# A change to a kernel

A Trainium2 kernel in raw Bass. Each change is traced through the code before it is run; then its result is given, and at the end why.

## The inputs

From the reference program:

~~~python
D_MODEL = 2048
BATCH = 1
SEQ = 512
DEPTH = 1
N_MEM = 256
MEM_HEADS = 4
MEM_HEAD_DIM = 128
MEM_WIDTH = MEM_HEADS * MEM_HEAD_DIM
MLA_HEADS = 8
QK_NOPE = 128
QK_ROPE = 64
V_HEAD = 128
Q_LORA = 512
KV_LORA = 512
ROPE_THETA = 10000.0
MAX_POS_OFFSET = 4096
Q_BLOCK = 128
MLA_WIDTH = MLA_HEADS * V_HEAD
LRU_WIDTH = 1024
LRU_BLOCKS = 8
LRU_BLOCK_DIM = LRU_WIDTH // LRU_BLOCKS
CONV_WIDTH = 4
CONV_PAD_LEFT = 2
LRU_C = 8.0
MIX_WIDTH = MLA_WIDTH + LRU_WIDTH
SPLIT_CQ = Q_LORA
SPLIT_CKV = SPLIT_CQ + KV_LORA
SPLIT_KPE = SPLIT_CKV + QK_ROPE
SPLIT_LRUX = SPLIT_KPE + LRU_WIDTH
IN_WIDTH = SPLIT_LRUX + LRU_WIDTH
PEER_HEADS = 8
N_KEYS = 128
N_EXPERTS = N_KEYS * N_KEYS
PEER_QUERY = 256
PEER_HALF = PEER_QUERY // 2
PEER_TOPK = 16
TOKEN_BLOCK = 128
DN_ALPHA = (2.0 * DEPTH) ** 0.25
DN_BETA = (8.0 * DEPTH) ** -0.25
LN_EPS = 1e-5
RMS_EPS = 1e-6
kernel_name = "hybrid_mla_rglru_peer_encoder"
~~~

The reference program's inputs, by name, type and shape:

~~~text
x: float32 [1, 512, 2048]
mem: float32 [1, 256, 2048]
positions: int32 [1, 512]
in_ln_g: float32 [2048]
in_ln_b: float32 [2048]
w_in: float32 [1, 2048, 3136]
q_norm_g: float32 [1, 512]
w_uq: float32 [1, 512, 1536]
kv_norm_g: float32 [1, 512]
w_ukv: float32 [1, 512, 2048]
conv_w: float32 [1, 4, 1024]
conv_b: float32 [1, 1024]
lru_wa: float32 [1, 2, 8, 128, 128]
lru_ba: float32 [1, 2, 1024]
lru_wx: float32 [1, 2, 8, 128, 128]
lru_bx: float32 [1, 2, 1024]
lru_lambda: float32 [1, 2, 1024]
attn_out_g: float32 [1, 1024]
lru_out_g: float32 [1, 1024]
w_out: float32 [1, 2048, 2048]
ln1_g: float32 [1, 2048]
ln1_b: float32 [1, 2048]
w_mq: float32 [1, 2048, 512]
w_mk: float32 [1, 2048, 512]
w_mv: float32 [1, 2048, 512]
w_mo: float32 [1, 512, 2048]
ln2_g: float32 [1, 2048]
ln2_b: float32 [1, 2048]
w_pq: float32 [1, 2048, 2048]
sub_keys1: float32 [1, 128, 128]
sub_keys2: float32 [1, 128, 128]
peer_u: float32 [1, 16384, 2048]
peer_v: float32 [1, 16384, 2048]
ln3_g: float32 [1, 2048]
ln3_b: float32 [1, 2048]
~~~

## The kernel

This version passes the check below. Parts that the changes do not touch are left out, as marked.

~~~python
import math
from contextlib import ExitStack
import numpy as np
import concourse.bass as bass
from concourse import mybir
F32 = mybir.dt.float32
I32 = mybir.dt.int32
U32 = mybir.dt.uint32
ALU = mybir.AluOpType
ACT = mybir.ActivationFunctionType
AX = mybir.AxisListType.X
P = 128
D = 2048
S = 512
NB = S // P
KT = D // P
MEM = 256
MH = 4
HEADS = 8
NOPE = 128
ROPE = 64
LORA = 512
LW = 1024
NL = LW // P
PH = 8
NK = 128
TOPK = 16
HK = PH * TOPK
HALVES = 2 * PH
CQ, CKV, KPE, LRUX = 512, 1024, 1088, 2112
ALPHA = 2.0 ** 0.25
LN_EPS = 1e-5
RMS_EPS = 1e-6
ATT_SCALE = (NOPE + ROPE) ** -0.5
MEM_SCALE = 128.0 ** -0.5
TW = 1024
NW = 8
BANK = 512
ARENA = 53 * 1000
C_CONVW, C_CONVB, C_BA, C_BX, C_LAM, C_QG, C_KVG, C_AG, C_LG, C_FREQ, C_SIGN = 0, 32, 40, 56, 72, 88, 92, 96, 104, 112, 113
NCOL = 114
TWO_PI_A = 6.28125
TWO_PI_B = float(np.float32(round((2 * math.pi - TWO_PI_A) * 2 ** 20) / 2 ** 20))
TWO_PI_C = float(2 * math.pi - TWO_PI_A - TWO_PI_B)
ROUND = 12582912.0
QUAD = [0, 1, 2, 3]
PE_ORDER = ([f"x1T{q}" for q in QUAD] + ["q", "qT", "sc", "pT", "pv"] + [f"wo{c}" for c in QUAD]
            + [f"x2T{q}" for q in QUAD]
            + ["pq0", "pq1", "pqT0", "pq2", "key0", "pqT1", "pq3", "key1", "pqT2", "key2", "pqT3", "key3"])
TILES_AT = {"q": 8, "wo0": 10, "wo1": 12, "wo2": 14, "wo3": 16, "pq0": 24, "pq1": 32, "pq2": 40, "pq3": 48}
PE_STEPS = [n for n in PE_ORDER if n not in TILES_AT]
ACT_STEPS = (["xs"] + [f"x1T{q}" for q in QUAD] + ["q", "qT", "exp", "pT", "pv"] + [f"x2T{q}" for q in QUAD]
             + ["keep", "pq0", "pq1", "pqT0", "pq2", "key0", "pqT1", "pq3", "key1", "pqT2", "key2", "pqT3", "key3"])
DVE_STEPS = ["max", "prob"] + [f"wo{c}" for c in QUAD] + ["x2"]
PE_AT = {n: k + 1 for k, n in enumerate(PE_STEPS)}
ACT_AT = {n: k + 1 for k, n in enumerate(ACT_STEPS)}
DVE_AT = {n: k + 1 for k, n in enumerate(DVE_STEPS)}
DB = 2
DT = DB * P
ET = 4
GROUPS = P // ET
JG = (NB - DB) * HK // 4
JB = HK // 4
TG = 32
JE, JM, JD = 4, 4, 6
J0 = JE * (NB - 1) + JM
STEPS = [[0, 1], [2], [3, 4], [5]]
assert J0 + JD * GROUPS // 4 == JG
HC = PH // 4
CH = HC * TOPK
class InOrder:
    def __init__(self, eng, sem):
        self.eng, self.sem, self.base, self.k, self.outer = eng, sem, 0, 0, []
    def __call__(self, ins, tick=None):
        ins.then_inc(self.sem, 1)
        self.k += 1
        self.eng.wait_ge(self.sem, self.base + self.k)
        if tick is not None:
            self.eng.sem_inc(tick, 1)
    def enter(self, i, per):
        self.outer.append((self.base + self.k, per))
        self.base, self.k = self.base + self.k + i * per, 0
    def leave(self, count):
        start, per = self.outer.pop()
        assert self.k == per, (self.k, per)
        self.base, self.k = start + count * per, 0
def build(nc, x, memT, pos, cols_d, w_once, w_block, wq_pairs, lru_w, keysT, gains, peer_u, peer_v, peer_ut,
          gates_d, out):
    N_ONCE = w_once.shape[0]
    N_BLOCK = w_block.shape[0]
    DENSE0 = N_ONCE + NB * N_BLOCK
    with ExitStack() as ctx:
        def sem(name):
            return ctx.enter_context(nc.semaphore(name))
        base = nc.sbuf_base
        arena = ctx.enter_context(nc.sbuf_tensor("arena", [P, ARENA], F32))
        at0 = [0]
        at_of = {}
        def place(name, cols, at=None, dt=F32):
            at = at0[0] if at is None else at
            at0[0] = at + cols
            at_of[name] = at
            assert at + cols <= ARENA
            v = arena[:, at:at + cols]
            return v if dt == F32 else v.bitcast(dt)
        X = place("X", NB * D, 0)
        A = place("A", KT * S, 8192)
        KN, V = A[:, 0:4096], A[:, 4096:8192]
        U_RING = A
        Y = place("Y", KT * S, 16384)
        MEMT = Y[:, 0:KT * MEM]
        V_RING = Y
        W = place("W", NW * TW, 24576)
        KM = place("KM", MH * MEM, 32768)
        VM = place("VM", 2 * 512, 33792)
        WD = [place(f"wd{e}", ET * DT, 32768 + e * ET * DT) for e in range(2)]
        C = place("C", 8 * S, 34816)
        GAIN_G, GAIN_B = C[:, 0:D], C[:, D:2 * D]
        GAIN1_G, GAIN1_B = A[:, 0:D], A[:, D:2 * D]
        at0[0] = 38912
        COLS = place("cols", NCOL)
        IDENT = place("ident", P)
        ONES = place("ones", P)
        KEYS = place("keys", 2 * NK)
        IOTA = place("iota", NK)
        C4 = place("c4", 16)
        SM = place("small", 256)
        IU = [place(f"iu{e}", 4, dt=I32) for e in range(2)]
        IV = [place(f"iv{e}", 4, dt=I32) for e in range(2)]
        DOT = [place(f"dot{e}", 4) for e in range(2)]
        GEL = [place(f"gel{e}", 4) for e in range(2)]
        AV = [place(f"act{e}", 4) for e in range(2)]
        SC = at0[0]
        COS, SINS, KR = (place(n, S) for n in ("cos", "sins", "kr"))
        RS = place("rs", S)
        SQ = [place(f"sq{e}", S) for e in range(2)]
        TMP, TMP2 = place("tmp", S), place("tmp2", S)
        SC2 = at0[0]
        LX = [place(f"lx{e}", S + 4) for e in range(2)]
        XC1 = [place(f"xc{e}", S) for e in range(2)]
        LWT = [place(f"lw{e}", 4 * P) for e in range(2)]
        R_ = [place(f"r{d}", S) for d in range(2)]
        I_ = [place(f"i{d}", S) for d in range(2)]
        D_ = [place(f"d{d}", S) for d in range(2)]
        H_ = [place(f"h{d}", S) for d in range(2)]
        at0[0] = SC2
        WQ = place("wq", 2048)
        QN = [place(f"qn{e}", S) for e in range(2)]
        QR = place("qr", S)
        PM = [place(f"pm{e}", S) for e in range(2)]
        PT = place("pt", 4 * S)
        VH = [place(f"vh{e}", 4 * P) for e in range(2)]
        at0[0] = SC
        XC = place("xc", D)
        XT = place("xT", D)
        PR, PRT = place("pr", 1024), place("prT", 1024)
        QB = [PR[:, e * 512:(e + 1) * 512] for e in range(2)]
        QT, OT = PRT[:, 0:512], PRT[:, 512:1024]
        SK = [place(f"key scores{e}", 512) for e in range(2)]
        CAND = place("cand", CH * TOPK)
        EQ = CAND
        TV = place("top values", 2 * CH)
        TI = place("top index", 2 * CH, dt=U32)
        TIF = place("top index as float", 2 * CH)
        CP = place("chosen places", CH, dt=U32)
        CA = place("first part", CH, dt=U32)
        CB = place("second part", CH, dt=U32)
        CAF, CBF = place("caf", CH), place("cbf", CH)
        S1, S2 = place("s1", CH), place("s2", CH)
        CV, GATE = place("chosen sums", HK), place("gate", HK)
# ... lines 171 to 173 left out
        ACC = place("acc", D)
        XT2 = place("xT dense", DB * D, SC)
        TB = arena[:, at_of["first keys"]:at_of["first keys"] + 3 * DT]
        WS = [place("ws0", NK * TG, 34816), place("ws1", NK * TG, at_of["pr"])]
        assert at0[0] <= at_of["idx"]
        OH = [place(f"one-hot{e}", 4 * 2 * NK, 32768 + e * 1024) for e in range(2)]
        at0[0] = at_of["pr"]
        G = [place(f"g{e}", ET * DT) for e in range(2)]
        GL = place("gelu", ET * DT)
        STATS, MV, RSTD, NEWTON = SM[:, 0:24], SM[:, 24:26], SM[:, 26:27], SM[:, 27:28]
        MX, NMX, RSUM, RINV = SM[:, 32:36], SM[:, 36:40], SM[:, 40:44], SM[:, 44:48]
        LM = [SM[:, 64 + 16 * k:80 + 16 * k] for k in range(6)]
        GS, GR = SM[:, 48:56], SM[:, 56:64]
        MX2 = [SM[:, 160 + 8 * e:161 + 8 * e] for e in range(2)]
        NM2 = [SM[:, 161 + 8 * e:162 + 8 * e] for e in range(2)]
        RSM2 = [SM[:, 162 + 8 * e:163 + 8 * e] for e in range(2)]
        RI2 = [SM[:, 163 + 8 * e:164 + 8 * e] for e in range(2)]
        ps = ctx.enter_context(nc.psum_tensor("ps", [P, 8, BANK], F32))
        def bank(k, n=BANK):
            return ps[:, k, 0:n]
        def col(k):
            return COLS[:, k:k + 1]
# ... lines 196 to 204 left out
        w_used = sem("w_used")
# ... lines 206 to 215 left out
        rms_sq, rms_mm, rms_done = sem("rms_sq"), sem("rms_mm"), sem("rms_done")
# ... lines 217 to 220 left out
        s_mm, nmx_done, exp_done, p_done = sem("s_mm"), sem("nmx_done"), sem("exp_done"), sem("p_done")
        t_mm, pt_ev, pv_mm, o_ev, vh_done = sem("t_mm"), sem("pt_ev"), sem("pv_mm"), sem("o_ev"), sem("vh_done")
# ... lines 223 to 237 left out
        dve_done, dve_tick, act_tick = sem("dve_done"), sem("dve_tick"), sem("act_tick")
# ... lines 239 to 271 left out
            def ring(k, before, src, split=False):
                s = (DENSE0 + k) % NW
                dst = W[:, s * TW:(s + 1) * TW]
                if split:
                    dst = dst.rearrange("p (t n) -> p t n", t=2)
                sp.wait_ge(w_used, before + (k - NW + 1))
                sp.dma_start(dst, src).then_inc(w_full[s], 16)
            def load_u(g, before):
                for k in range(NW):
                    ring(k, before, peer_ut[bass.ds(g * NW + k, 1), :, :].rearrange("t p n -> p (t n)"))
            def load_v(g, before):
                for k in range(NW):
                    c, m = k // 2, k % 2
                    ring(k, before, v_tiles[bass.ds(g * ET + 2 * m, 2), :, c * 512:(c + 1) * 512
                                            ].rearrange("t p n -> p t n"), True)
            def load_gates(g, par):
                sp.dma_start(WD[par].rearrange("p (g n) -> p g n", g=DT // TG),
                             gates_d[:, :, bass.ds(g * (ET * TG), ET * TG)].rearrange("g p n -> p g n")
                             ).then_inc(wd_in[par], 16)
# ... lines 291 to 318 left out
        def _(pool):
            pool.memset(IDENT, 0.0).then_inc(consts_set, 1)
            pool.memset(ONES, 1.0).then_inc(consts_set, 1)
            for e in range(2):
# ... lines 323 to 328 left out
            for n in range(NL):
                if n >= 2:
                    pool.wait_ge(r_mm, n - 1)
                pool.dma_start(LWT[n % 2], lru_w[n]).then_inc(lw_full[n % 2], 16)
            pool.wait_ge(lru_done, NL + 1)
            pool.dma_start(WQ, wq_pairs[0]).then_inc(wq_full, 16)
            pool.wait_ge(kv_ev, 16)
            def copy_v(hp):
                for e in range(2):
                    pool.wait_ge(pv_mm, hp * 2 + (e + 1))
                    pool.sem_inc(pool_tick, 1)
                    pool.tensor_copy(VH[e].rearrange("p (t v) -> p t v", t=4),
                                     V.rearrange("p (t w) -> p t w", t=4)[:, :, bass.ds(hp * 256 + e * P, P)]
                                     ).then_inc(vh_done, 1)
# ... lines 343 to 355 left out
            def index(dst, j, ready, n):
                pool.tensor_copy(dst, IDX4[:, bass.ds(j * 4, 4)]).then_inc(ready, 1)
                pool.wait_ge(ready, n)
                pool.sem_inc(pool_tick, 1)
            def row(ring, table, idx, s, full, free, need):
                pool.wait_ge(free, need)
                pool.sem_inc(pool_tick, 1)
                pool.indirect_dma_start(ring[:, s * D:(s + 1) * D], None, table,
                                        bass.IndirectOffsetOnAxis(ap=idx[:, s:s + 1], axis=0)
                                        ).then_inc(full[s], 16)
            def rows(j, par, last=False):
                if not last:
                    index(IU[1 - par], j + 1, iu_set, j + 2)
                index(IV[par], j, iv_set, j + 1)
                for s in range(4):
                    if not last:
                        row(U_RING, peer_u, IU[1 - par], s, u_full, u_free, j * 4 + (s + 5))
                    row(V_RING, peer_v, IV[par], s, v_full, v_free, j * 4 + (s + 1))
# ... lines 374 to 383 left out
        def _(pe):
            def tile_wait(t, ahead=0):
                pe.wait_ge(w_full[t % NW], ahead * (16 // NW) + 16 * (t // NW + 1))
            def tile(t):
                return W[:, (t % NW) * TW:(t % NW + 1) * TW]
            pe.sem_inc(t_mm, 2)
            pe.sem_inc(pv_mm, 2)
            pe.sem_inc(oh_free, 2)
            pe.wait_ge(mem_in, 16)
            t = 0
            for h in range(MH):
                for half in range(2):
                    tile_wait(t)
                    for k in range(8):
                        kt = half * 8 + k
                        last = pe.matmul(bank(h, MEM), tile(t)[:, k * P:(k + 1) * P], MEMT[:, kt * MEM:(kt + 1) * MEM],
                                         start=(kt == 0), stop=(kt == KT - 1))
# ... lines 401 to 425 left out
            def from_x0(out_ap, t, ahead):
                for half in range(2):
                    tile_wait(t + half, ahead)
                    for k in range(8):
                        kt = half * 8 + k
                        last = pe.matmul(out_ap, tile(t + half)[:, k * P:(k + 1) * P], A[:, kt * S:(kt + 1) * S],
                                         start=(kt == 0), stop=(kt == KT - 1))
                    last.then_inc(w_used, 1)
# ... lines 434 to 446 left out
            t += 8 * (NL // 2)
            pe.wait_ge(xbank_free, NL + 2)
            pe.wait_ge(gbank_free, NL + 2)
            pe.wait_ge(rbank_free, NL + 1)
            with pe.Fori(0, 2) as i:
                for j in range(4):
# ... lines 453 to 457 left out
            t += 4
            def squares(first, count, b):
                for r in range(count):
                    pe.wait_ge(rms_sq, first + r + 1)
                    pe.matmul(bank(b), ONES, SQ[(first + r) % 2], start=(r == 0), stop=(r == count - 1)
                              ).then_inc(rms_mm, 1)
            pe.wait_ge(l2_ev, 8)
            squares(0, 4, 2)
            squares(4, 4, 3)
            pe.wait_ge(rms_done, 1)
            for hh in range(HEADS // 2):
                if hh >= 2:
# ... lines 470 to 476 left out
                t += 1
            pe.wait_ge(rms_done, 2)
            pe.wait_ge(kr_done, 1)
            for half in range(2):
                if half:
                    pe.wait_ge(kv_ev, 12)
                for j in range(2):
                    tile_wait(t)
                    for b in range(NB):
                        for k in range(2):
                            kt = 2 * j + k
                            last = pe.matmul(bank(b), C[:, kt * S + b * P:kt * S + (b + 1) * P],
                                             tile(t)[:, k * 512:(k + 1) * 512], start=(kt == 0), stop=(kt == 3))
                    last.then_inc(w_used, 1)
                    t += 1
            pe.wait_ge(kv_ev, 16)
            with pe.Fori(0, HEADS // 2) as hp:
                pe.wait_ge(wq_full, hp * 16 + 16)
                pe.wait_ge(qr_done, hp + 1)
                pe.wait_ge(o_ev, hp * 2 + 2)
                for part, done in ((2, None), (3, qpe_mm), (0, qn_mm), (1, qn_mm)):
                    for k in range(4):
                        last = pe.matmul(bank(part), WQ[:, part * 512 + k * P:part * 512 + (k + 1) * P],
                                         C[:, (4 + k) * S:(5 + k) * S], start=(k == 0), stop=(k == 3))
                    if done is not None:
                        last.then_inc(done, 1)
                def scores(n):
                    e, qb = n // 4, n % 4
                    pe.wait_ge(exp_done, hp * 8 + (n + 1))
                    if n == 0:
                        pe.wait_ge(qr_done, hp + 2)
                        pe.wait_ge(qn_ev, hp * 2 + 1)
                    if n == 4:
                        pe.wait_ge(qn_ev, hp * 2 + 2)
                    pe.matmul(bank(4 + n % 2), QN[e][:, qb * P:(qb + 1) * P], KN[:, bass.ds(hp * 1024 + e * S, S)],
                              start=True, stop=False)
                    pe.matmul(bank(4 + n % 2), QR[e * 64:(e + 1) * 64, qb * P:(qb + 1) * P],
                              KR[e * 64:(e + 1) * 64, :], start=False, stop=True).then_inc(s_mm, 1)
                def turn(n):
                    pe.wait_ge(p_done, hp * 8 + (n + 1))
                    pe.wait_ge(pt_ev, hp * 8 + (n + 1))
                    for k in range(4):
                        last = pe.transpose(ps[:, 6 + n % 2, k * P:(k + 1) * P], PM[n % 2][:, k * P:(k + 1) * P], IDENT)
                    last.then_inc(t_mm, 1)
                def values(e):
                    pe.wait_ge(pt_ev, hp * 8 + (4 * e + 6))
                    pe.wait_ge(vh_done, hp * 2 + (e + 1))
                    for k in range(4):
                        last = pe.matmul(bank(e), VH[e][:, k * P:(k + 1) * P], PT[:, k * S:(k + 1) * S],
                                         start=(k == 0), stop=(k == 3))
                    last.then_inc(pv_mm, 1)
                pe.wait_ge(qn_ev, hp * 2 + 2)
                scores(0)
                for n in range(1, 8):
                    scores(n)
                    turn(n - 1)
                    if n == 4:
                        values(0)
                turn(7)
                values(1)
            squares(8, 8, 2)
            squares(16, 8, 3)
            pe.wait_ge(rms_done, 4)
            pe.wait_ge(o_ev, HEADS + 2)
            with pe.Fori(0, 2) as i:
                for cc in range(2):
                    pe.wait_ge(o_added, i * 8 + (4 * cc + 4))
                    for j in range(8):
                        tile_wait(t + 8 * cc + j, i * 16)
                        for b in range(NB):
                            for k in range(2):
                                kt = 2 * j + k
                                last = pe.matmul(bank(4 * cc + b), Y[:, kt * S + b * P:kt * S + (b + 1) * P],
                                                 tile(t + 8 * cc + j)[:, k * 512:(k + 1) * 512],
                                                 start=(kt == 0), stop=(kt == KT - 1))
                        last.then_inc(w_used, 1)
            t += 32
            assert t == N_ONCE
            with pe.Fori(0, NB) as b:
                def did(ins, name):
                    ins.then_inc(e_mm, 1)
                    order.append(name)
                def seen(name):
                    pe.wait_ge(e_ev, b * len(ACT_STEPS) + ACT_AT[name])
                def told(name):
                    pe.wait_ge(e_dv, b * len(DVE_STEPS) + DVE_AT[name])
                order = []
                tt = [N_ONCE]
                def wtile():
                    tile_wait(tt[0], b * N_BLOCK)
                    return tile(tt[0])
                def used(ins):
                    ins.then_inc(w_used, 1)
                    tt[0] += 1
                def turned(src, q, name):
                    for k in range(4):
                        kt = 4 * q + k
                        last = pe.transpose(ps[:, 4 + q, k * P:(k + 1) * P], src[:, kt * P:(kt + 1) * P], IDENT)
                    did(last, name)
# ... lines 576 to 653 left out
            def dense_tile(k, before):
                t = DENSE0 + k
                pe.wait_ge(w_full[t % NW], before * (16 // NW) + (16 * (t // NW + 1)))
                return tile(t)
            xt2 = XT2.rearrange("p (b k t) -> p b k t", b=DB, k=KT)
            def all_u(g, par, before):
                pe.wait_ge(gl_done, g * 2 + 2)
                for et in range(ET):
                    for half in range(2):
                        w = dense_tile(2 * et + half, before)
                        for k in range(8):
                            kt = half * 8 + k
                            last = pe.matmul(ps[:, par * 2 + et // 2, (et % 2) * DT:(et % 2 + 1) * DT],
                                             w[:, k * P:(k + 1) * P], xt2[:, :, kt, :],
                                             start=(kt == 0), stop=(kt == KT - 1))
                        last.then_inc(w_used, 1)
            def all_v(g, par, before):
                pe.wait_ge(g_ready, g + 2)
                for c in QUAD:
                    pe.wait_ge(x_added, g * 8 + (2 * c + 2))
                    for m in range(2):
                        w = dense_tile(2 * c + m, before)
                        for tb in range(DB):
                            for t in range(2):
                                et = 2 * m + t
                                last = pe.matmul(bank(4 + (c % 2) * 2 + tb), G[par][:, et * DT + tb * P:et * DT + (tb + 1) * P],
                                                 w[:, t * 512:(t + 1) * 512], start=(et == 0), stop=(et == ET - 1))
                        last.then_inc(w_used, 1)
# ... lines 682 to 714 left out
        def _(act):
            def tick():
                act.sem_inc(act_tick, 1)
            def evict(dst, src):
                return act.activation(dst, src, ACT.Copy)
            act.sem_inc(xbank_free, 2)
            act.sem_inc(gbank_free, 2)
            act.sem_inc(rbank_free, 1)
            act.sem_inc(exp_done, 2)
            act.sem_inc(pt_ev, 2)
            act.sem_inc(o_ev, 2)
            act.sem_inc(gl_done, 4)
            act.sem_inc(ws_ev, 2)
            act.wait_ge(lam_abs, 1)
            act.activation(LM[1], LM[0], ACT.Exp, scale=-1.0).then_inc(lam_exp, 1)
            act.wait_ge(angle, 1)
            act.activation(SINS, RS, ACT.Sin, scale=col(C_SIGN))
            act.activation(COS, COS, ACT.Sin).then_inc(rope_tab, 1)
            for h in range(MH):
# ... lines 734 to 772 left out
            with act.Fori(0, 2) as i:
                for j in range(4):
                    act.wait_ge(w_used, i * 8 + (48 + 2 * j + 2))
                    tick()
                    evict(C[:, bass.ds(i * 2048 + j * S, S)], ps[:, bass.ds(i * 4 + j, 1), :].rearrange("p a n -> p (a n)")
                          ).then_inc(l2_ev, 1)
            def squares(first, count, src):
                for r in range(first, first + count):
                    if r >= 2:
                        act.wait_ge(rms_mm, r - 1)
                    act.activation(SQ[r % 2], src[:, (r - first) * S:(r - first + 1) * S], ACT.Square
                                   ).then_inc(rms_sq, 1)
# ... lines 785 to 787 left out
            for hh in range(HEADS // 2):
                act.wait_ge(w_used, 68 + hh + 1)
                for h in (2 * hh, 2 * hh + 1):
                    evict(KN[:, h * S:(h + 1) * S], bank(4 + h % 4)).then_inc(kv_ev, 1)
            for half in range(2):
                act.wait_ge(w_used, 72 + 2 * half + 2)
                for b in range(NB):
                    evict(V[:, b * 1024 + half * 512:b * 1024 + (half + 1) * 512], bank(b)).then_inc(kv_ev, 1)
            act.wait_ge(lru_done, NL + 1)
            with act.Fori(0, HEADS // 2) as hp:
                for e in range(2):
                    act.wait_ge(qn_mm, hp * 2 + (e + 1))
                    evict(QN[e], bank(e)).then_inc(qn_ev, 1)
                def exp(n):
                    act.wait_ge(nmx_done, hp * 8 + (n + 1))
                    act.wait_ge(t_mm, hp * 8 + (n + 1))
                    act.activation(PM[n % 2], bank(4 + n % 2), ACT.Exp, bias=NM2[n % 2], scale=ATT_SCALE,
                                   accum_out=RSM2[n % 2]).then_inc(exp_done, 1)
                def turned(n):
                    act.wait_ge(t_mm, hp * 8 + (n + 3))
                    if n % 4 == 0:
                        act.wait_ge(pv_mm, hp * 2 + (n // 4 + 2))
                    qb = n % 4
                    evict(PT.rearrange("p (k s) -> p k s", k=4)[:, :, qb * P:(qb + 1) * P],
                          bank(6 + n % 2).rearrange("p (k s) -> p k s", k=4)).then_inc(pt_ev, 1)
                def output(e):
                    act.wait_ge(pv_mm, hp * 2 + (e + 3))
                    tick()
                    evict(Y[:, bass.ds(hp * 1024 + e * S, S)], bank(e)).then_inc(o_ev, 1)
                exp(0)
                for n in range(1, 8):
                    exp(n)
                    if n == 5:
                        output(0)
                    turned(n - 1)
                turned(7)
                output(1)
            act.wait_ge(o_ev, HEADS + 2)
            squares(8, 8, Y)
            squares(16, 8, Y[:, 8 * S:16 * S])
            def gate_exps(n):
                act.wait_ge(top_done, n)
                act.activation(GATE, GATE, ACT.Exp).then_inc(gate_exp, 1)
            def gelu_rows(j, par):
                act.wait_ge(u_free, j * 4 + 8)
                act.wait_ge(act_done, j + 1)
                act.activation(GEL[par], DOT[par], ACT.Gelu).then_inc(gel_done, 1)
            def steps(b, names, between=None):
                def product(name):
                    if name in TILES_AT:
                        act.wait_ge(w_used, b * N_BLOCK + (N_ONCE + TILES_AT[name]))
                    else:
                        act.wait_ge(e_mm, b * len(PE_STEPS) + PE_AT[name])
                for name in names:
# ... lines 842 to 863 left out
                    elif name == "exp":
                        act.wait_ge(e_dv, b * len(DVE_STEPS) + DVE_AT["max"])
                        for h in range(MH):
                            last = act.activation(PR[:, h * MEM:(h + 1) * MEM],
# ... lines 868 to 883 left out
            HEAD = ACT_STEPS[:ACT_AT["qT"]]
            TAIL = ACT_STEPS[ACT_AT["qT"]:]
            steps(0, HEAD)
            steps(0, TAIL)
            act.wait_ge(e_ev, ACT_AT["keep"])
            act.activation(ACC, X[:, 0:D], ACT.Copy, scale=ALPHA).then_inc(acc_ready, 1)
            steps(1, HEAD)
            gate_exps(1)
            gelu_rows(0, 0)
            def with_rows(b, j, after):
                steps(b, TAIL, {"pv": (j + 1, 1), "pq0": (j + 2, 0), "key1": (j + 3, 1)})
                after()
                gelu_rows(j + 4, 0)
                gate_exps(b + 1)
            with act.Fori(0, NB - 2) as i:
                with_rows(i + 1, i * JE, lambda: steps(i + 2, HEAD))
            def dense_tokens():
                for n in range(4 * DB):
                    act.wait_ge(xt_mm, n + 1)
                    evict(XT2[:, n * 512:(n + 1) * 512], bank(n % 4)).then_inc(xt_ev, 1)
                act.activation(X[:, 2 * D:4 * D], X[:, 2 * D:4 * D], ACT.Copy, scale=ALPHA).then_inc(scaled, 1)
            with_rows(NB - 1, (NB - 2) * JE, dense_tokens)
            gelu_rows(J0 - 3, 1)
            gelu_rows(J0 - 2, 0)
            act.wait_ge(tb_mm, 1)
            evict(TB, ps[:, 4:6, :].rearrange("p a n -> p (a n)")[:, 0:3 * DT]).then_inc(tb_ev, 1)
            for half in range(2):
                with act.Fori(half * (DT // TG // 4), (half + 1) * (DT // TG // 4)) as i:
# ... lines 912 to 920 left out
            def gelu_dense(g, par, before):
                act.wait_ge(g_ready, g + 1)
                for k in range(2):
                    act.wait_ge(w_used, before + (DENSE0 + 4 * k + 4))
                    act.activation(GL[:, k * 512:(k + 1) * 512], bank(par * 2 + k), ACT.Gelu).then_inc(gl_done, 1)
            def four_groups(i, switch=False, last=False):
                for k in range(4):
                    def rows(n):
                        j = i * JD + (J0 + n + 1)
                        if last and n == JD - 1:
                            return
                        gelu_rows(j, (J0 + n + 1) % 2)
                        if switch and j == JB:
                            act.wait_ge(y_ready, 1)
                            act.activation(ACC, X[:, D:2 * D], ACT.Copy, scale=ALPHA).then_inc(acc_ready, 1)
                    rows(STEPS[k][0])
                    if isinstance(i, int) and i == 0 and k == 0:
# ... lines 938 to 950 left out
        def _(dve):
            link = InOrder(dve, dve_done)
            def tick():
                dve.sem_inc(dve_tick, 1)
            def rsqrt(y, v, t):
                link(dve.tensor_scalar(y.bitcast(I32), v.bitcast(I32), 1, None, ALU.logical_shift_right))
                link(dve.tensor_scalar(y.bitcast(I32), y.bitcast(I32), -1.0, float(0x5f3759df), ALU.mult, ALU.add))
                for _ in range(3):
                    link(dve.tensor_tensor(t, y, y, ALU.mult))
                    link(dve.tensor_tensor(t, t, v, ALU.mult))
                    link(dve.tensor_scalar(t, t, -0.5, 1.5, ALU.mult, ALU.add))
                    link(dve.tensor_tensor(y, y, t, ALU.mult))
            def norm(src, dst, gain, bias, hold=None):
                for k in range(4):
                    last = dve.bn_stats(STATS[:, 6 * k:6 * k + 6], src[:, k * 512:(k + 1) * 512])
                link(last, hold)
                link(dve.bn_aggr(MV, STATS))
                link(dve.tensor_scalar(MV[:, 1:2], MV[:, 1:2], LN_EPS, None, ALU.add))
                rsqrt(RSTD, MV[:, 1:2], NEWTON)
                link(dve.tensor_scalar(dst, src, MV[:, 0:1], RSTD, ALU.subtract, ALU.mult))
                link(dve.tensor_tensor(dst, dst, gain, ALU.mult))
                return dve.tensor_tensor(dst, dst, bias, ALU.add)
# ... lines 973 to 1014 left out
            with dve.Fori(0, NL // 2) as i:
# ... lines 1016 to 1018 left out
                    def cw(k):
                        return COLS[:, bass.ds(i * 2 + (C_CONVW + k * NL + e), 1)]
# ... lines 1021 to 1051 left out
                link.leave(NL // 2)
            def rms(units, b, count, gains_at, region):
                dve.wait_ge(rms_mm, units)
                link(dve.tensor_scalar(TMP2, bank(b), 1.0 / (count * P), RMS_EPS, ALU.mult, ALU.add))
                rsqrt(RS, TMP2, TMP)
                for k in range(count):
                    r = region[:, k * S:(k + 1) * S]
                    last = dve.scalar_tensor_tensor(out=r, in0=r, scalar=col(gains_at + k), in1=RS,
                                                    op0=ALU.mult, op1=ALU.mult)
                last.then_inc(rms_done, 1)
            dve.wait_ge(rope_tab, 1)
            rms(4, 2, 4, C_KVG, C)
            rms(8, 3, 4, C_QG, C[:, 4 * S:8 * S])
            dve.wait_ge(w_used, 68)
            dve.tensor_tensor(KR, bank(0), COS, ALU.mult)
            link(dve.tensor_tensor(TMP, bank(1), SINS, ALU.mult))
            dve.tensor_tensor(KR, KR, TMP, ALU.add).then_inc(kr_done, 1)
            with dve.Fori(0, HEADS // 2) as hp:
                link.enter(hp, 1 + 8 * 2)
                dve.wait_ge(qpe_mm, hp + 1)
                dve.tensor_tensor(QR, bank(2), COS, ALU.mult)
                link(dve.tensor_tensor(TMP, bank(3), SINS, ALU.mult))
                dve.tensor_tensor(QR, QR, TMP, ALU.add).then_inc(qr_done, 1)
                def row_max(n):
                    dve.wait_ge(s_mm, hp * 8 + (n + 1))
                    link(dve.tensor_reduce(MX2[n % 2], bank(4 + n % 2), AX, ALU.max))
                    dve.tensor_scalar(NM2[n % 2], MX2[n % 2], -ATT_SCALE, None, ALU.mult).then_inc(nmx_done, 1)
                row_max(0)
                for n in range(8):
                    if n < 7:
                        row_max(n + 1)
                    dve.wait_ge(exp_done, hp * 8 + (n + 3))
                    link(dve.reciprocal(RI2[n % 2], RSM2[n % 2]))
                    dve.tensor_scalar(PM[n % 2], PM[n % 2], RI2[n % 2], None, ALU.mult).then_inc(p_done, 1)
                link.leave(HEADS // 2)
            rms(16, 2, 8, C_AG, Y)
            rms(24, 3, 8, C_LG, Y[:, 8 * S:16 * S])
            with dve.Fori(0, 2) as i:
                for cc in range(2):
                    dve.wait_ge(w_used, i * 16 + (76 + 8 * cc + 8))
                    for b in range(NB):
                        xs = X[:, bass.ds(i * 1024 + (b * D + cc * 512), 512)]
                        dve.scalar_tensor_tensor(out=xs, in0=xs, scalar=ALPHA, in1=bank(4 * cc + b),
                                                 op0=ALU.mult, op1=ALU.add).then_inc(o_added, 1)
            dve.wait_ge(o_added, 24)
            dve.wait_ge(gain1_in, 32)
            def first_norm(b):
                xb = X[:, b * D:(b + 1) * D]
                norm(xb, xb, GAIN1_G, GAIN1_B).then_inc(ln1_done, 1)
            first_norm(0)
            dve.wait_ge(gain2_in, 32)
            def soft(b):
                def evicted(name):
                    dve.wait_ge(e_ev, b * len(ACT_STEPS) + ACT_AT[name])
                dve.wait_ge(e_mm, b * len(PE_STEPS) + PE_AT["sc"])
                link(dve.tensor_reduce(MX, ps[:, 6:8, :].rearrange("p a (c m) -> p (a c) m", m=MEM), AX, ALU.max))
                dve.tensor_scalar(NMX, MX, -MEM_SCALE, None, ALU.mult).then_inc(e_dv, 1)
                evicted("exp")
                link(dve.reciprocal(RINV, RSUM))
                pr = PR.rearrange("p (h m) -> p h m", h=MH)
                dve.tensor_tensor(pr, pr, RINV.unsqueeze(2).broadcast_to([P, MH, MEM]), ALU.mult).then_inc(e_dv, 1)
            def second_norm(b):
                for c in QUAD:
                    dve.wait_ge(w_used, b * N_BLOCK + (N_ONCE + TILES_AT[f"wo{c}"]))
                    xs = XC[:, c * 512:(c + 1) * 512]
                    dve.scalar_tensor_tensor(out=xs, in0=xs, scalar=ALPHA, in1=bank(4 + c),
                                             op0=ALU.mult, op1=ALU.add).then_inc(e_dv, 1)
                dve.wait_ge(e_dv, b * len(DVE_STEPS) + DVE_AT["wo3"])
                norm(XC, XC, GAIN_G, GAIN_B, dve_tick).then_inc(e_dv, 1)
# ... lines 1121 to 1123 left out
                        def at(t, n):
                            return t[:, n * TOPK + half * 8:n * TOPK + half * 8 + 8]
# ... lines 1126 to 1142 left out
                def four(t):
                    return t.rearrange("p (h k a) -> p h k a", h=HC, k=TOPK)
# ... lines 1145 to 1166 left out
            def below_top():
                dve.tensor_tensor(gate, cv, cv[:, :, 0:1].broadcast_to([P, PH, TOPK]), ALU.subtract
                                  ).then_inc(top_done, 1)
            def gates(b):
                dve.wait_ge(gate_exp, b + 1)
                link(dve.tensor_reduce(GS, gate, AX, ALU.add))
                link(dve.reciprocal(GR, GS))
                dve.tensor_tensor(GATE4[:, bass.ds(b * HK, HK)].rearrange("p (h k) -> p h k", k=TOPK), gate,
                                  GR.unsqueeze(2).broadcast_to([P, PH, TOPK]), ALU.mult).then_inc(routed, 1)
# ... lines 1176 to 1183 left out
            def dot(j, par, s, b):
                dve.wait_ge(u_full[s], j * 16 + 16)
                r = U_RING[:, s * D:(s + 1) * D]
                dve.tensor_tensor_reduce(r, r, X[:, b * D:(b + 1) * D], 1.0, 0.0, ALU.mult, ALU.add,
                                         DOT[par][:, s:s + 1]).then_inc(u_free, 1)
            def add_row(j, par, s):
                dve.wait_ge(v_full[s], j * 16 + 16)
                dve.wait_ge(v_free, j * 4 + (s + 4))
                dve.scalar_tensor_tensor(out=ACC, in0=V_RING[:, s * D:(s + 1) * D], scalar=AV[par][:, s:s + 1],
                                         in1=ACC, op0=ALU.mult, op1=ALU.add).then_inc(v_free, 1)
            def step(j, par, b):
                if b is not None:
                    dot(j + 1, 1 - par, 0, b)
                dve.wait_ge(gel_done, j + 1)
                dve.tensor_tensor(AV[par], GEL[par], GATE4[:, bass.ds(j * 4, 4)], ALU.mult).then_inc(act_done, 1)
                if b is not None:
                    dot(j + 1, 1 - par, 1, b)
# ... lines 1201 to 1207 left out
            def rest(b, j):
                step(j, 0, 0)
                second_norm(b)
                step(j + 1, 1, 0)
                routing(b, 0)
                step(j + 2, 0, 0)
                routing(b, 1)
                routing(b, 2)
                step(j + 3, 1, 0)
                routing(b, 3)
                below_top()
                gates(b)
# ... lines 1220 to 1250 left out
            def weigh(g, par, n):
                dve.wait_ge(gl_done, g * 2 + 6)
                dve.wait_ge(wd_in[par], n)
                dve.tensor_tensor(G[par].rearrange("p (e g t) -> p e g t", e=ET, t=TG),
                                  GL.rearrange("p (e g t) -> p e g t", e=ET, t=TG),
                                  WD[par].rearrange("p (g e t) -> p e g t", e=ET, t=TG), ALU.mult).then_inc(g_ready, 1)
            def add_dense(before, chunks):
                for c in chunks:
                    dve.wait_ge(w_used, before + (DENSE0 + 2 * c + 2))
                    for tb in range(DB):
                        xs = X[:, (NB - DB + tb) * D + c * 512:(NB - DB + tb) * D + (c + 1) * 512]
                        dve.tensor_tensor(xs, xs, bank(4 + (c % 2) * 2 + tb), ALU.add).then_inc(x_added, 1)
# ... lines 1263 to 1301 left out
def kernel(**a):
    import concourse.bacc as bacc
    from concourse.bass_utils import run_bass_kernel_spmd as run
    def f(name):
        return np.asarray(a[name])
    def tiles(w):
        k, n = w.shape[0] // P, w.shape[1]
        t = w.reshape(k, P, n).transpose(1, 0, 2).reshape(P, k * n)
        return t.reshape(P, -1, TW).transpose(1, 0, 2)
    def columns(v):
        return v.reshape(-1, P).T
    w_in, w_uq, w_ukv, w_out = f("w_in")[0], f("w_uq")[0], f("w_ukv")[0], f("w_out")[0]
    kpe = w_in[:, CKV:KPE]
    swap = np.concatenate([kpe[:, ROPE // 2:], kpe[:, :ROPE // 2]], 1)
    once = [tiles(f("w_mk")[0][:, h * P:(h + 1) * P]) for h in range(MH)] + [tiles(f("w_mv")[0])]
# ... lines 1317 to 1320 left out
    for first in (CQ, 0):
        for j in range(4):
            once.append(tiles(w_in[:, first + j * P:first + (j + 1) * P]))
    once += [tiles(np.concatenate([kpe, kpe], 1)), tiles(np.concatenate([swap, swap], 1))]
    ukv = w_ukv.reshape(LORA, HEADS, 2 * P)
    for h in range(0, HEADS, 2):
        once.append(np.concatenate([ukv[:, h + e, :P].reshape(4, P, P).transpose(1, 0, 2).reshape(1, P, 512)
                                    for e in range(2)], 2))
    v_cols = ukv[:, :, P:].reshape(LORA, HEADS * P)
    once += [tiles(v_cols[:, half * 512:(half + 1) * 512]) for half in range(2)]
    once += [tiles(w_out[:, c * 512:(c + 1) * 512]) for c in range(4)]
    w_once = np.concatenate(once, 0)
    w_mo, w_pq = f("w_mo")[0], f("w_pq")[0]
    w_block = np.concatenate([tiles(f("w_mq")[0])] + [tiles(w_mo[:, c * 512:(c + 1) * 512]) for c in range(4)]
                             + [tiles(w_pq[:, c * 512:(c + 1) * 512]) for c in range(4)], 0)
    uq = w_uq.reshape(4, P, HEADS, NOPE + ROPE).transpose(1, 2, 0, 3)
    pairs = []
    for h in range(0, HEADS, 2):
        half = ROPE // 2
        pe = np.concatenate([uq[:, h, :, NOPE:], uq[:, h + 1, :, NOPE:]], 2)
        sw = np.concatenate([uq[:, h + e, :, NOPE + o:NOPE + o + half] for e in range(2) for o in (half, 0)], 2)
        pairs.append(np.stack([uq[:, h, :, :NOPE], uq[:, h + 1, :, :NOPE], pe, sw], 1).reshape(P, 2048))
# ... lines 1343 to 1362 left out
    args = [nc.dram_tensor(k, v.shape, mybir.dt.from_np(v.dtype), kind="ExternalInput").ap() for k, v in arrays.items()]
    out = nc.dram_tensor("y", (S, D), F32, kind="ExternalOutput").ap()
    gates_d = nc.dram_tensor("dense_gates", (DT // TG, P, NK * TG), F32, kind="Internal").ap()
# ... lines 1366 to 1369 left out
~~~

## The check

Each version is built for the chip and then run in the instruction-level simulator with its race detector on. The run must end, and the outputs must be finite and agree with the reference within bounds. A version can fail by a data race, a semaphore race, a deadlock, NaN or inf, wrong values, a read of memory that it has not written, or a refusal by the build. The simulator fills memory that was never written with NaN and refuses most reads of bytes that still belong to an earlier tile.

## Change 1, to the kernel above

~~~diff
--- before.py
+++ after.py
@@ -43,6 +43,7 @@
 TWO_PI_B = float(np.float32(round((2 * math.pi - TWO_PI_A) * 2 ** 20) / 2 ** 20))
 TWO_PI_C = float(2 * math.pi - TWO_PI_A - TWO_PI_B)
 ROUND = 12582912.0
+SCORE_BANKS = [4, 5, 2, 3]
 QUAD = [0, 1, 2, 3]
 PE_ORDER = ([f"x1T{q}" for q in QUAD] + ["q", "qT", "sc", "pT", "pv"] + [f"wo{c}" for c in QUAD]
             + [f"x2T{q}" for q in QUAD]
@@ -147,7 +148,7 @@
         WQ = place("wq", 2048)
         QN = [place(f"qn{e}", S) for e in range(2)]
         QR = place("qr", S)
-        PM = [place(f"pm{e}", S) for e in range(2)]
+        PM = [place(f"pm{e}", S) for e in range(4)]
         PT = place("pt", 4 * S)
         VH = [place(f"vh{e}", 4 * P) for e in range(2)]
         at0[0] = SC
@@ -184,10 +185,10 @@
         MX, NMX, RSUM, RINV = SM[:, 32:36], SM[:, 36:40], SM[:, 40:44], SM[:, 44:48]
         LM = [SM[:, 64 + 16 * k:80 + 16 * k] for k in range(6)]
         GS, GR = SM[:, 48:56], SM[:, 56:64]
-        MX2 = [SM[:, 160 + 8 * e:161 + 8 * e] for e in range(2)]
-        NM2 = [SM[:, 161 + 8 * e:162 + 8 * e] for e in range(2)]
-        RSM2 = [SM[:, 162 + 8 * e:163 + 8 * e] for e in range(2)]
-        RI2 = [SM[:, 163 + 8 * e:164 + 8 * e] for e in range(2)]
+        MX2 = [SM[:, 160 + 8 * e:161 + 8 * e] for e in range(4)]
+        NM2 = [SM[:, 161 + 8 * e:162 + 8 * e] for e in range(4)]
+        RSM2 = [SM[:, 162 + 8 * e:163 + 8 * e] for e in range(4)]
+        RI2 = [SM[:, 163 + 8 * e:164 + 8 * e] for e in range(4)]
         ps = ctx.enter_context(nc.psum_tensor("ps", [P, 8, BANK], F32))
         def bank(k, n=BANK):
             return ps[:, k, 0:n]
@@ -386,7 +387,7 @@
                 pe.wait_ge(w_full[t % NW], ahead * (16 // NW) + 16 * (t // NW + 1))
             def tile(t):
                 return W[:, (t % NW) * TW:(t % NW + 1) * TW]
-            pe.sem_inc(t_mm, 2)
+            pe.sem_inc(t_mm, 4)
             pe.sem_inc(pv_mm, 2)
             pe.sem_inc(oh_free, 2)
             pe.wait_ge(mem_in, 16)
@@ -490,6 +491,7 @@
                     last.then_inc(w_used, 1)
                     t += 1
             pe.wait_ge(kv_ev, 16)
+            squares(8, 8, 7)
             with pe.Fori(0, HEADS // 2) as hp:
                 pe.wait_ge(wq_full, hp * 16 + 16)
                 pe.wait_ge(qr_done, hp + 1)
@@ -502,21 +504,24 @@
                         last.then_inc(done, 1)
                 def scores(n):
                     e, qb = n // 4, n % 4
+                    to = bank(SCORE_BANKS[n % 4])
                     pe.wait_ge(exp_done, hp * 8 + (n + 1))
                     if n == 0:
                         pe.wait_ge(qr_done, hp + 2)
                         pe.wait_ge(qn_ev, hp * 2 + 1)
                     if n == 4:
                         pe.wait_ge(qn_ev, hp * 2 + 2)
-                    pe.matmul(bank(4 + n % 2), QN[e][:, qb * P:(qb + 1) * P], KN[:, bass.ds(hp * 1024 + e * S, S)],
+                    pe.matmul(to, QN[e][:, qb * P:(qb + 1) * P], KN[:, bass.ds(hp * 1024 + e * S, S)],
                               start=True, stop=False)
-                    pe.matmul(bank(4 + n % 2), QR[e * 64:(e + 1) * 64, qb * P:(qb + 1) * P],
+                    pe.matmul(to, QR[e * 64:(e + 1) * 64, qb * P:(qb + 1) * P],
                               KR[e * 64:(e + 1) * 64, :], start=False, stop=True).then_inc(s_mm, 1)
                 def turn(n):
                     pe.wait_ge(p_done, hp * 8 + (n + 1))
                     pe.wait_ge(pt_ev, hp * 8 + (n + 1))
+                    if n == 1:
+                        pe.wait_ge(rms_done, 3)
                     for k in range(4):
-                        last = pe.transpose(ps[:, 6 + n % 2, k * P:(k + 1) * P], PM[n % 2][:, k * P:(k + 1) * P], IDENT)
+                        last = pe.transpose(ps[:, 6 + n % 2, k * P:(k + 1) * P], PM[n % 4][:, k * P:(k + 1) * P], IDENT)
                     last.then_inc(t_mm, 1)
                 def values(e):
                     pe.wait_ge(pt_ev, hp * 8 + (4 * e + 6))
@@ -527,28 +532,30 @@
                     last.then_inc(pv_mm, 1)
                 pe.wait_ge(qn_ev, hp * 2 + 2)
                 scores(0)
-                for n in range(1, 8):
+                scores(1)
+                for n in range(2, 8):
                     scores(n)
-                    turn(n - 1)
-                    if n == 4:
+                    turn(n - 2)
+                    if n == 5:
                         values(0)
+                turn(6)
                 turn(7)
                 values(1)
-            squares(8, 8, 2)
-            squares(16, 8, 3)
-            pe.wait_ge(rms_done, 4)
+            squares(16, 8, 7)
             pe.wait_ge(o_ev, HEADS + 2)
             with pe.Fori(0, 2) as i:
                 for cc in range(2):
                     pe.wait_ge(o_added, i * 8 + (4 * cc + 4))
                     for j in range(8):
+                        if j == 4:
+                            pe.wait_ge(rms_done, 4)
                         tile_wait(t + 8 * cc + j, i * 16)
                         for b in range(NB):
                             for k in range(2):
-                                kt = 2 * j + k
+                                kt = (2 * j + k + NL) % KT
                                 last = pe.matmul(bank(4 * cc + b), Y[:, kt * S + b * P:kt * S + (b + 1) * P],
                                                  tile(t + 8 * cc + j)[:, k * 512:(k + 1) * 512],
-                                                 start=(kt == 0), stop=(kt == KT - 1))
+                                                 start=(kt == NL), stop=(kt == NL - 1))
                         last.then_inc(w_used, 1)
             t += 32
             assert t == N_ONCE
@@ -720,7 +727,7 @@
             act.sem_inc(xbank_free, 2)
             act.sem_inc(gbank_free, 2)
             act.sem_inc(rbank_free, 1)
-            act.sem_inc(exp_done, 2)
+            act.sem_inc(exp_done, 4)
             act.sem_inc(pt_ev, 2)
             act.sem_inc(o_ev, 2)
             act.sem_inc(gl_done, 4)
@@ -794,6 +801,7 @@
                 for b in range(NB):
                     evict(V[:, b * 1024 + half * 512:b * 1024 + (half + 1) * 512], bank(b)).then_inc(kv_ev, 1)
             act.wait_ge(lru_done, NL + 1)
+            squares(8, 8, Y[:, 8 * S:16 * S])
             with act.Fori(0, HEADS // 2) as hp:
                 for e in range(2):
                     act.wait_ge(qn_mm, hp * 2 + (e + 1))
@@ -801,10 +809,10 @@
                 def exp(n):
                     act.wait_ge(nmx_done, hp * 8 + (n + 1))
                     act.wait_ge(t_mm, hp * 8 + (n + 1))
-                    act.activation(PM[n % 2], bank(4 + n % 2), ACT.Exp, bias=NM2[n % 2], scale=ATT_SCALE,
-                                   accum_out=RSM2[n % 2]).then_inc(exp_done, 1)
+                    act.activation(PM[n % 4], bank(SCORE_BANKS[n % 4]), ACT.Exp, bias=NM2[n % 4], scale=ATT_SCALE,
+                                   accum_out=RSM2[n % 4]).then_inc(exp_done, 1)
                 def turned(n):
-                    act.wait_ge(t_mm, hp * 8 + (n + 3))
+                    act.wait_ge(t_mm, hp * 8 + (n + 5))
                     if n % 4 == 0:
                         act.wait_ge(pv_mm, hp * 2 + (n // 4 + 2))
                     qb = n % 4
@@ -815,16 +823,17 @@
                     tick()
                     evict(Y[:, bass.ds(hp * 1024 + e * S, S)], bank(e)).then_inc(o_ev, 1)
                 exp(0)
-                for n in range(1, 8):
+                exp(1)
+                for n in range(2, 8):
                     exp(n)
-                    if n == 5:
+                    if n == 6:
                         output(0)
-                    turned(n - 1)
+                    turned(n - 2)
+                turned(6)
                 turned(7)
                 output(1)
             act.wait_ge(o_ev, HEADS + 2)
-            squares(8, 8, Y)
-            squares(16, 8, Y[:, 8 * S:16 * S])
+            squares(16, 8, Y)
             def gate_exps(n):
                 act.wait_ge(top_done, n)
                 act.activation(GATE, GATE, ACT.Exp).then_inc(gate_exp, 1)
@@ -1066,6 +1075,7 @@
             dve.tensor_tensor(KR, bank(0), COS, ALU.mult)
             link(dve.tensor_tensor(TMP, bank(1), SINS, ALU.mult))
             dve.tensor_tensor(KR, KR, TMP, ALU.add).then_inc(kr_done, 1)
+            rms(16, 7, 8, C_LG, Y[:, 8 * S:16 * S])
             with dve.Fori(0, HEADS // 2) as hp:
                 link.enter(hp, 1 + 8 * 2)
                 dve.wait_ge(qpe_mm, hp + 1)
@@ -1074,18 +1084,18 @@
                 dve.tensor_tensor(QR, QR, TMP, ALU.add).then_inc(qr_done, 1)
                 def row_max(n):
                     dve.wait_ge(s_mm, hp * 8 + (n + 1))
-                    link(dve.tensor_reduce(MX2[n % 2], bank(4 + n % 2), AX, ALU.max))
-                    dve.tensor_scalar(NM2[n % 2], MX2[n % 2], -ATT_SCALE, None, ALU.mult).then_inc(nmx_done, 1)
+                    link(dve.tensor_reduce(MX2[n % 4], bank(SCORE_BANKS[n % 4]), AX, ALU.max))
+                    dve.tensor_scalar(NM2[n % 4], MX2[n % 4], -ATT_SCALE, None, ALU.mult).then_inc(nmx_done, 1)
                 row_max(0)
+                row_max(1)
                 for n in range(8):
-                    if n < 7:
-                        row_max(n + 1)
-                    dve.wait_ge(exp_done, hp * 8 + (n + 3))
-                    link(dve.reciprocal(RI2[n % 2], RSM2[n % 2]))
-                    dve.tensor_scalar(PM[n % 2], PM[n % 2], RI2[n % 2], None, ALU.mult).then_inc(p_done, 1)
+                    if n < 6:
+                        row_max(n + 2)
+                    dve.wait_ge(exp_done, hp * 8 + (n + 5))
+                    link(dve.reciprocal(RI2[n % 4], RSM2[n % 4]))
+                    dve.tensor_scalar(PM[n % 4], PM[n % 4], RI2[n % 4], None, ALU.mult).then_inc(p_done, 1)
                 link.leave(HEADS // 2)
-            rms(16, 2, 8, C_AG, Y)
-            rms(24, 3, 8, C_LG, Y[:, 8 * S:16 * S])
+            rms(24, 7, 8, C_AG, Y)
             with dve.Fori(0, 2) as i:
                 for cc in range(2):
                     dve.wait_ge(w_used, i * 16 + (76 + 8 * cc + 8))
@@ -1328,7 +1338,8 @@
                                     for e in range(2)], 2))
     v_cols = ukv[:, :, P:].reshape(LORA, HEADS * P)
     once += [tiles(v_cols[:, half * 512:(half + 1) * 512]) for half in range(2)]
-    once += [tiles(w_out[:, c * 512:(c + 1) * 512]) for c in range(4)]
+    w_mix = np.roll(w_out, w_out.shape[0] // 2, 0)
+    once += [tiles(w_mix[:, c * 512:(c + 1) * 512]) for c in range(4)]
     w_once = np.concatenate(once, 0)
     w_mo, w_pq = f("w_mo")[0], f("w_pq")[0]
     w_block = np.concatenate([tiles(f("w_mq")[0])] + [tiles(w_mo[:, c * 512:(c + 1) * 512]) for c in range(4)]
~~~

### Trace

1. The hunks, in the diff's order:
   - `SCORE_BANKS = [4, 5, 2, 3]`.
   - `PM` goes from 2 to 4 slots, which moves `PT` and `VH` up by 1024 columns.
   - `MX2`, `NM2`, `RSM2`, `RI2` get 4 slots in `SM`.
   - PE: `t_mm` seed 2 to 4.
   - PE: `squares(8, 8, 7)` before the head loop. Scores go to four banks, `turn(1)` waits `rms_done` 3, and the schedule runs two scores ahead.
   - PE: `squares(16, 8, 7)` after the loop. The output product starts at `kt` 8 and waits `rms_done` 4 at `j == 4`.
   - ACT: `exp_done` seed 2 to 4, LRU squares before the loop, `exp`/`turned` counts and order, final squares over `Y`.
   - DVE: `rms(16, 7, 8, C_LG, ...)` before the loop, deeper `row_max`, `rms(24, 7, 8, C_AG, Y)` after.
   - Host: `w_out` rolled by half its rows.

2. Space. `cols` to `small` take 114+128+128+256+128+16+256 = 1026, and the small pairs take 40, so `SC` = 38912+1066 = 39978. Eight S-wide slots give `SC2` = 44074. Then `WQ` 2048, `QN` 1024, `QR` 512, `PM` 2048, `PT` 2048, `VH` 1024 sum to 8704, ending at 52778. `ARENA` is 53000, so the assert in `place` holds with 222 columns (888 bytes) left.

3. Overlays. `LX` starts at 44074 and `H_` ends at 44074+1032+1024+1024+4096 = 51250. `PM` (47658..49706) lies over `R_`, `I_`, `D_`, and `PT` (49706..51754) over `D_`, `H_`. Does anything write them early? ACT writes them after `act.wait_ge(lru_done, NL + 1)`. `VH` (51754..52778) is above the recurrence buffers. Later overlays such as `ACC` are written after the attention. In `SM` the last new column is 163+24 = 187, below 256 and above `LM`, which ends at 160. Closed by these addresses.

4. Score banks. `scores(4)` rewrites bank 4 and waits `exp_done` >= 5 = 4+1, so `exp(0)` has finished. `exp(0)` waited for `nmx_done`, which follows `row_max(0)`. For n=6, bank 2: wait 7 = 4+3, `exp(2)` done. At hp=1, n=0: wait 9 = 4+5, `exp(4)` of hp 0, the last user of bank 4. At hp=3, n=7: wait 32 = 4+28, `exp(3)` of hp 3. The count is exact.

5. Banks 2 and 3 also hold the rope products. Can `scores(2)` overwrite bank 2 before DVE has read it? `scores(0)` waits `qr_done >= hp + 2`, and that increment sits on the add after `link(dve.tensor_tensor(TMP, bank(3), SINS, ALU.mult))`, so both bank reads are over. In reverse, can part 2 of hp=1 overwrite scores 6? PE had passed `turn(7)`, which waits `p_done` 8, after `exp(7)`. DVE's `row_max` reads precede those exps. No engine still reads banks 2 or 3.

6. `PM` and statistics. `exp(n)` waits `t_mm >= hp*8+n+1`: for n=4, 5 = 4+1, so `turn(0)` is done with `PM[0]`. That turn waited for `p_done`, so DVE has also read `RSM2[0]` and finished scaling. At hp=1, n=0, 9 = 4+5 is `turn(4)`. `NM2[0]` is rewritten by `row_max(4)` after `s_mm` 5, which followed `exp_done` 5. `RI2` and `MX2` stay on DVE, and the read-after-write from `reciprocal` passes through `link`, a real semaphore wait as the Trainium skill's VectorE page demands. DVE's wait `hp*8+(n+5)` is 4+n+1, which is `exp(n)` exactly.

7. Transposes. `turned(n)` waits `hp*8+n+5` = seed 4 plus n+1 turns, which is right. `turn(n)` waits `pt_ev` n+1 with seed 2, so `turned(n-2)` has emptied bank 6+n%2. `turned(4)` also waits `pv_mm` hp*2+3, that is `values(0)`, before it rewrites `PT`.

8. Is there a cycle in the deeper schedule? First trips:
   - PE issues scores 0, 1, 2, then `turn(0)`. DVE does `row_max` 0, 1, 2, then scales 0; `s_mm` 3 precedes `turn(0)`. ACT does exp 0, 1, 2, then `turned(0)`.
   - Middle, n=5: PE does scores 5, `turn(3)`, `values(0)`. `turn(3)` needs `p_done` 4, for which DVE first does `row_max(5)`, already fed by scores 5. `values(0)` needs `pt_ev` 6 = 2+4, `turned(3)`. ACT reaches it after `exp(5)`, which needs `turn(1)`.
   - ACT at n=6: `exp(6)`, `output(0)` on `pv_mm` 3, `turned(4)`. `turned(4)` needs `turn(4)`, issued after scores 6.
   - Tail: `turn(6)` needs `p_done` 7 and `turned(4)`. `turn(7)` needs `turned(5)`. `values(1)` needs `pt_ev` 10, all eight.

   Every wait points backwards. `InOrder` counts 1 + 2 + 6 + 8 = 17 = `1 + 8 * 2`, so `link.leave` passes.

9. Moved LRU norm. PE reaches `squares(8, 8, 7)` after `kv_ev` 16, when ACT has emptied banks 4 to 7 and 0 to 3. ACT then squares r = 8..15, each waiting `rms_mm` r-1 before reusing `SQ[r % 2]`. PE waits `rms_sq` 9..16, and DVE waits `rms_mm` 16 after `kr_done`, which PE needed earlier. There is no cycle. DVE scales `Y` in place only after all eight squares were consumed. Its read of bank 7 precedes `rms_done` 3, awaited by `turn(1)` before the first write to bank 7. `turn(0)` uses bank 6.

10. Is the LRU half of `Y` written when ACT first squares it? The gate is `lru_done >= NL + 1`. The incrementing lines are left out. The printed uses show that the same count lets the pool overwrite `LX` and ACT overwrite `R_`..`H_`, so it stands for the end of the recurrence. Whether the final store to `Y` carries it is not shown. Nothing printed contradicts it, and a small doubt remains.

11. Second norm. ACT waits `o_ev` 10 = 2+8, then squares r = 16..23 of `Y[:, 0:8*S]`. PE enters `squares(16, 8, 7)` after `values(1)`, whose `pt_ev` wait covered the last eviction of bank 7. `rms(24, 7, 8, C_AG, Y)` gives `rms_done` 4.

12. Output product. For j=0..3, `kt` = 8..15, the LRU half, final since `rms_done` 3. At j=4 PE waits `rms_done` 4, then reads `kt` 0..7. Can cc=0 collide with a late reader? It writes banks 0 to 3: 0 and 1 are emptied by `o_ev` 10, and 2 and 3 by step 5. Bank 7, read by DVE in the norm, is first written at cc=1, after that wait. `start=(kt == 8)` is the first matmul per bank and `stop=(kt == 7)` the last, so the accumulation group opens properly.

13. Weights. `np.roll(w_out, 1024, 0)` puts row 1024 at row 0, so tile j holds rows of `kt` = (2j+k+8)%16. That matches `Y`. Gains: `C_LG` goes with the upper half and `C_AG` with the lower, as before.

14. Unprinted waiters on `t_mm` or `exp_done` would see a shifted seed. Lines 239 to 271 and 291 to 318 are left out and may hold some. The printed waits all fit the new seeds. Space on `rms_done`: the values 3 and 4 keep their meaning as counts but swap halves, and only PE's printed waits use them.

15. Weighing. No printed line fails. The riskiest new access is the early read of `Y[:, 8*S:16*S]` by ACT, guarded by `act.wait_ge(lru_done, NL + 1)`. Next is the sharing of banks 2 and 3, closed by `pe.wait_ge(qr_done, hp + 2)`. If something does fail, a race on that early `Y` read would come first. The forecast is that the version passes.

Verdict before the run: it passes the check (chance of passing: 87 in 100).

### Result

The version passed the check.

## Why change 1 passed

A near version failed with a data race:

~~~text
PsumBankConflict: PSUM bank conflict (core 0): DVE READ(ps) and the earlier PE WRITE(ps) both use PSUM bank 3, partitions 0-31, and nothing orders them: the earlier instruction is PE instruction #992 and engine DVE is only synchronized with PE instructions through #984.
Prior Instruction I-1832 :  PE Matmult out=[dt.float32@ps_set+1536:[[4096, 128], [1, 512]]] in=[dt.float32@arena_set+29184:[[53000, 128], [1, 512]], dt.float32@arena_set+21376:[[53000, 128], [1, 128]]] start_tensor_calc=False stop_tensor_calc=False tile_size=(128, 128) tile_position=(0, 0)  update:S[w_used]++1
[cut]
~~~

From that version to this one:

~~~diff
--- before.py
+++ after.py
@@ -542,5 +542,5 @@
                 turn(7)
                 values(1)
-            squares(16, 8, 3)
+            squares(16, 8, 7)
             pe.wait_ge(o_ev, HEADS + 2)
             with pe.Fori(0, 2) as i:
@@ -1096,5 +1096,5 @@
                     dve.tensor_scalar(PM[n % 4], PM[n % 4], RI2[n % 4], None, ALU.mult).then_inc(p_done, 1)
                 link.leave(HEADS // 2)
-            rms(24, 3, 8, C_AG, Y)
+            rms(24, 7, 8, C_AG, Y)
             with dve.Fori(0, 2) as i:
                 for cc in range(2):
~~~

The easiest place to break is the second norm, which now overlaps the output product. PE runs tiles j = 0 to 3 of `cc` 0 on the LRU half before `pe.wait_ge(rms_done, 4)` at `j == 4`. Those tiles write banks 0 to 3 while DVE may still be reading the sum of squares in `rms(24, 7, 8, C_AG, Y)`. That read is in bank 7. `cc` 1 is the first to write bank 7, and it comes after the `rms_done` 4 wait.

The near version kept that sum in bank 3. Its message names a PE write at `ps_set+1536`, which is 3 × 512, so bank 3. Its operand `arena_set+21376` is 16384 + 9 × 512 + 384, so `kt` 9, b 3, in tile j = 0. That is before the wait. The DVE reader is likely the `bank(b)` read in `rms(24, 3, 8, C_AG, Y)`.

Bank 7 is also free to write: `values(1)` waits `pt_ev` at `hp * 8 + 10`, so every transpose eviction is over before `squares(16, 8, 7)`.

The message gives the deciding rule: two engines may not use one PSUM bank on the same partitions unordered. The Trainium skill's PSUM page says the same for the chip, per bank and 32-partition quadrant, reads included.

The trace in hindsight. The forecast was right. Step 12 decided it: "Bank 7, read by DVE in the norm, is first written at cc=1, after that wait." Step 11 supplied the other side, bank 7 emptied before the second norm. Step 15 nevertheless ranked the early `Y` read and banks 2 and 3 above this place. Steps 3 and 10 leaned on the left-out increments of `lru_done`, and step 14 on left-out lines; the pass settles those doubts for the simulator only.

To carry over. When a wait is moved later into a matmul loop so that it overlaps another engine's PSUM read, list the banks the loop writes before the wait and check that the bank being read is not among them.
